# Reordering for overlap: first-weight split and vector turn in setup, deferred squares in the down projection, and issue order of the SGU row output

A Trainium2 kernel in Tile, reviewed for correctness before it was run.

## The reference

~~~python
import jax, jax.numpy as jnp
from jax import lax
import numpy as np
D_MODEL = 1024
BATCH = 1
SEQ = 512
DEPTH = 2
DEC_BATCH = 8
DEC_SEQ = 16
PAST_LEN = 128
CHUNK = 64
N_MIXERS = 2
N_RET_LAYERS = (DEPTH + 1) // 2
N_SGU_LAYERS = DEPTH // 2
RET_HEADS = 4
RET_DK = D_MODEL // RET_HEADS
RET_DV = 2 * RET_DK
RET_QK = RET_HEADS * RET_DK
RET_V = RET_HEADS * RET_DV
ROPE_BASE = 10000.0
SGU_CHUNK = 128
SGU_GROUPS = 4
SGU_D = 3 * D_MODEL
SGU_DG = SGU_D // SGU_GROUPS
FFN_D = 2816
CONV_W = 3
EPS = 1e-6
kernel_name = "hybrid_retention_sgu_convffn_stream_step"
def _rmsnorm(x, g):
    xf = x.astype(jnp.float32)
    y = xf * lax.rsqrt(jnp.mean(xf * xf, axis=-1, keepdims=True) + EPS)
    return (y * g.astype(jnp.float32)).astype(x.dtype)
def _modulate(x, g, shift, scale):
    return _rmsnorm(x, g) * (1 + scale[:, None, :]) + shift[:, None, :]
def _rotary(x, pos):
    half = x.shape[-1] // 2
    inv = jnp.power(ROPE_BASE, -jnp.arange(half, dtype=jnp.float32) / half)
    ang = pos[:, None] * inv[None, :]
    cos = jnp.cos(ang)[None, :, None, :]
    sin = jnp.sin(ang)[None, :, None, :]
    x1, x2 = x[..., :half], x[..., half:]
    return jnp.concatenate([x1 * cos - x2 * sin, x1 * sin + x2 * cos], axis=-1)
def _retention_block(S, qkv, log_gamma):
    q, k, v = qkv
    L = q.shape[1]
    idx = jnp.arange(L, dtype=jnp.float32)
    dist = jnp.abs(idx[:, None] - idx[None, :])
    intra = jnp.exp(log_gamma[:, None, None] * dist[None])
    scores = jnp.einsum('blhd,bshd->bhls', q, k) * intra[None]
    o = jnp.einsum('bhls,bshe->blhe', scores, v)
    q_dec = jnp.exp((idx[:, None] + 1.0) * log_gamma[None, :])
    o = o + jnp.einsum('blhd,bhde->blhe', q * q_dec[None, :, :, None], S)
    k_dec = jnp.exp((L - 1.0 - idx)[:, None] * log_gamma[None, :])
    S = S * jnp.exp(L * log_gamma)[None, :, None, None] + jnp.einsum(
        'blhd,blhe->bhde', k * k_dec[None, :, :, None], v)
    return S, o
def _retention(h, S0, pos0, w_in, gn_g, w_out):
    B, T, _ = h.shape
    proj = h @ w_in
    q = proj[..., :RET_QK].reshape(B, T, RET_HEADS, RET_DK).astype(jnp.float32)
    k = proj[..., RET_QK:2 * RET_QK].reshape(B, T, RET_HEADS, RET_DK).astype(jnp.float32)
    v = proj[..., 2 * RET_QK:2 * RET_QK + RET_V].reshape(B, T, RET_HEADS, RET_DV).astype(jnp.float32)
    gate = proj[..., 2 * RET_QK + RET_V:]
    pos = pos0 + jnp.arange(T, dtype=jnp.float32)
    q = _rotary(q, pos) * (RET_DK ** -0.5)
    k = _rotary(k, pos)
    L = min(T, CHUNK)
    n = T // L
    def to_blocks(a):
        return a.reshape(B, n, L, *a.shape[2:]).swapaxes(0, 1)
    log_gamma = jnp.log(1.0 - jnp.exp2(-5.0 - jnp.arange(RET_HEADS, dtype=jnp.float32)))
    S, o = lax.scan(lambda s, xs: _retention_block(s, xs, log_gamma),
                    S0.astype(jnp.float32), (to_blocks(q), to_blocks(k), to_blocks(v)))
    o = o.swapaxes(0, 1).reshape(B, T, RET_HEADS, RET_DV)
    mu = jnp.mean(o, axis=-1, keepdims=True)
    var = jnp.mean(jnp.square(o - mu), axis=-1, keepdims=True)
    o = ((o - mu) * lax.rsqrt(var + EPS)).reshape(B, T, RET_V) * gn_g.astype(jnp.float32)
    y = (jax.nn.silu(gate) * o.astype(h.dtype)) @ w_out
    return y, S
def _sgu(h, w_in, ln_g, ln_b, w_s, b_s, w_out):
    B, T, _ = h.shape
    z = jax.nn.gelu(h @ w_in)
    u, v = z[..., :SGU_D], z[..., SGU_D:]
    vf = v.astype(jnp.float32)
    mu = jnp.mean(vf, axis=-1, keepdims=True)
    var = jnp.mean(jnp.square(vf - mu), axis=-1, keepdims=True)
    v = ((vf - mu) * lax.rsqrt(var + EPS) * ln_g + ln_b).astype(h.dtype)
    L = min(T, SGU_CHUNK)
    n = T // L
    blk = jnp.arange(SGU_CHUNK) // CHUNK
    w = jnp.where(blk[None, :] <= blk[:, None], w_s, 0)[:, :L, :L]
    mixed = jnp.einsum('gps,bnsgc->bnpgc', w, v.reshape(B, n, L, SGU_GROUPS, SGU_DG))
    mixed = mixed + b_s[:, :L].T[None, None, :, :, None]
    y = (u * mixed.reshape(B, T, SGU_D)) @ w_out
    return y, v
def _conv_ffn(h, buf, w_up, conv_w, conv_b, w_down):
    a = h @ w_up
    T = a.shape[1]
    ap = jnp.concatenate([buf.astype(a.dtype), a], axis=1)
    c = conv_b
    for j in range(CONV_W):
        c = c + ap[:, j:j + T] * conv_w[j]
    gate, val = c[..., :FFN_D], c[..., FFN_D:]
    return (jax.nn.silu(gate) * val) @ w_down, ap[:, -(CONV_W - 1):]
def setup_inputs(seed: int = 0) -> dict:
    key = jax.random.key(seed)
    ks = iter(jax.random.split(key, 32))
    D = D_MODEL
    def nrm(shape, s):
        return s * jax.random.normal(next(ks), shape, jnp.float32)
    return {
        "x_prompt": nrm((BATCH, SEQ, D), 1.0),
        "x_sample": nrm((DEC_BATCH, DEC_SEQ, D), 1.0),
        "state_ret": nrm((N_RET_LAYERS, DEC_BATCH, RET_HEADS, RET_DK, RET_DV), 4.0),
        "state_ffn_conv": nrm((DEPTH, DEC_BATCH, CONV_W - 1, 2 * FFN_D), 1.0),
        "c_prompt": nrm((BATCH, D), 1.0),
        "c_sample": nrm((DEC_BATCH, D), 1.0),
        "w_ada": nrm((DEPTH, D, 6 * D), 0.5 * D ** -0.5),
        "b_ada": nrm((DEPTH, 6 * D), 0.02),
        "norm_mix_g": 1.0 + nrm((DEPTH, D), 0.02),
        "norm_ffn_g": 1.0 + nrm((DEPTH, D), 0.02),
        "ret_w_in": nrm((N_RET_LAYERS, D, 2 * RET_QK + 2 * RET_V), D ** -0.5),
        "ret_gn_g": 1.0 + nrm((N_RET_LAYERS, RET_V), 0.02),
        "ret_w_out": nrm((N_RET_LAYERS, RET_V, D), RET_V ** -0.5),
        "sgu_w_in": nrm((N_SGU_LAYERS, D, 2 * SGU_D), D ** -0.5),
        "sgu_ln_g": 1.0 + nrm((N_SGU_LAYERS, SGU_D), 0.02),
        "sgu_ln_b": nrm((N_SGU_LAYERS, SGU_D), 0.02),
        "sgu_w_s": nrm((N_SGU_LAYERS, SGU_GROUPS, SGU_CHUNK, SGU_CHUNK), 0.5 * SGU_CHUNK ** -0.5),
        "sgu_b_s": 1.0 + nrm((N_SGU_LAYERS, SGU_GROUPS, SGU_CHUNK), 0.02),
        "sgu_w_out": nrm((N_SGU_LAYERS, SGU_D, D), SGU_D ** -0.5),
        "ffn_w_up": nrm((DEPTH, D, 2 * FFN_D), D ** -0.5),
        "ffn_conv_w": nrm((DEPTH, CONV_W, 2 * FFN_D), CONV_W ** -0.5),
        "ffn_conv_b": nrm((DEPTH, 2 * FFN_D), 0.02),
        "ffn_w_down": nrm((DEPTH, FFN_D, D), FFN_D ** -0.5),
        "final_g": 1.0 + nrm((D,), 0.02),
    }
def reference(x_prompt, x_sample, state_ret, state_ffn_conv, c_prompt, c_sample,
              w_ada, b_ada, norm_mix_g, norm_ffn_g,
              ret_w_in, ret_gn_g, ret_w_out,
              sgu_w_in, sgu_ln_g, sgu_ln_b, sgu_w_s, sgu_b_s, sgu_w_out,
              ffn_w_up, ffn_conv_w, ffn_conv_b, ffn_w_down, final_g):
    xp, xs = x_prompt, x_sample
    Bp = xp.shape[0]
    ret_p, ret_s, conv_p, conv_s, sgu_s = [], [], [], [], []
    for i in range(DEPTH):
        mod_p = jax.nn.silu(c_prompt) @ w_ada[i] + b_ada[i]
        mod_s = jax.nn.silu(c_sample) @ w_ada[i] + b_ada[i]
        sh1p, sc1p, g1p, sh2p, sc2p, g2p = jnp.split(mod_p, 6, axis=-1)
        sh1s, sc1s, g1s, sh2s, sc2s, g2s = jnp.split(mod_s, 6, axis=-1)
        hp = _modulate(xp, norm_mix_g[i], sh1p, sc1p)
        hs = _modulate(xs, norm_mix_g[i], sh1s, sc1s)
        j = i // N_MIXERS
        if i % N_MIXERS == 0:
            zero_state = jnp.zeros((Bp, RET_HEADS, RET_DK, RET_DV), jnp.float32)
            op, Sp = _retention(hp, zero_state, 0, ret_w_in[j], ret_gn_g[j], ret_w_out[j])
            os_, Ss = _retention(hs, state_ret[j], PAST_LEN, ret_w_in[j], ret_gn_g[j], ret_w_out[j])
            ret_p.append(Sp.astype(xp.dtype))
            ret_s.append(Ss.astype(state_ret.dtype))
        else:
            op, _ = _sgu(hp, sgu_w_in[j], sgu_ln_g[j], sgu_ln_b[j], sgu_w_s[j], sgu_b_s[j], sgu_w_out[j])
            os_, vs = _sgu(hs, sgu_w_in[j], sgu_ln_g[j], sgu_ln_b[j], sgu_w_s[j], sgu_b_s[j], sgu_w_out[j])
            sgu_s.append(vs)
        xp = xp + g1p[:, None, :] * op
        xs = xs + g1s[:, None, :] * os_
        hp = _modulate(xp, norm_ffn_g[i], sh2p, sc2p)
        hs = _modulate(xs, norm_ffn_g[i], sh2s, sc2s)
        zero_buf = jnp.zeros((Bp, CONV_W - 1, 2 * FFN_D), hp.dtype)
        fp, bp = _conv_ffn(hp, zero_buf, ffn_w_up[i], ffn_conv_w[i], ffn_conv_b[i], ffn_w_down[i])
        fs, bs = _conv_ffn(hs, state_ffn_conv[i], ffn_w_up[i], ffn_conv_w[i], ffn_conv_b[i], ffn_w_down[i])
        conv_p.append(bp)
        conv_s.append(bs)
        xp = xp + g2p[:, None, :] * fp
        xs = xs + g2s[:, None, :] * fs
    y_prompt = _rmsnorm(xp, final_g)
    y_sample = _rmsnorm(xs, final_g)
    return (y_prompt, y_sample, jnp.stack(ret_p), jnp.stack(ret_s),
            jnp.stack(conv_p), jnp.stack(conv_s), jnp.stack(sgu_s))
_first_inputs = setup_inputs
def setup_inputs(seed=0):
    import zlib
    import numpy as np
    out = dict(_first_inputs(seed))
    spreads = {}
    factors = {'norm_ffn_g': 2.804,
     'ret_gn_g': 8.0,
     'sgu_ln_g': 2.889,
     'sgu_ln_b': 2.872,
     'sgu_b_s': 8.0,
     'ffn_conv_b': 7.485,
     'final_g': 2.897}
    for name, (base, spread) in spreads.items():
        noise = np.random.default_rng([zlib.crc32(name.encode()), seed]).standard_normal(out[name].shape)
        drawn = base * np.exp(spread * noise) if base else spread * noise
        out[name] = __import__('jax').numpy.asarray(drawn.astype(out[name].dtype))
    for name, factor in factors.items():
        out[name] = (out[name] * factor).astype(out[name].dtype)
    return out
_narrow_inputs = setup_inputs
def setup_inputs(seed=0):
    out = dict(_narrow_inputs(seed))
    wider = {'sgu_ln_g': 3.23, 'sgu_ln_b': 3.25, 'sgu_b_s': 5.56, 'final_g': 3.25}
    for name, times in wider.items():
        mean = out[name].mean()
        out[name] = (mean + times * (out[name] - mean)).astype(out[name].dtype)
    return out
_drawn_inputs = setup_inputs
def setup_inputs(seed=0):
    import zlib
    import numpy as np
    out = dict(_drawn_inputs(seed))
    spreads = {}
    factors = {}
    for name, (base, spread) in spreads.items():
        noise = np.random.default_rng([zlib.crc32(name.encode()), seed]).standard_normal(out[name].shape)
        drawn = base * np.exp(spread * noise) if base else spread * noise
        out[name] = __import__('jax').numpy.asarray(drawn.astype(out[name].dtype))
    for name, factor in factors.items():
        out[name] = (out[name] * factor).astype(out[name].dtype)
    return out
~~~

## The kernel before

This version passed the check below.

Parts that the change does not touch are left out, as marked.

~~~python
from contextlib import ExitStack
import numpy as np
import concourse.bacc as bacc
import concourse.bass as bass
import concourse.tile as tile
from concourse import mybir
from concourse.bass_utils import run_bass_kernel_spmd
from concourse.masks import make_identity
F32 = mybir.dt.float32
F32R = mybir.dt.float32r
I32 = mybir.dt.int32
ACT = mybir.ActivationFunctionType
ALU = mybir.AluOpType
PSUM = bass.MemoryType.PSUM
DRAM = bass.MemoryType.DRAM
D = 1024
KD = 8
SEQ = 512
NB = 8
T = 16
NA, NBH = 384, 256
R = 640
NSEQ = 9
HEADS = 4
DK, DV = 256, 512
SGU = 3072
FFN = 2816
NF = 22
EPS = 1e-6
CH = 64
class Trunk:
    def __init__(self, ctx, tc, io):
        self.tc, self.nc, self.io, self.ctx = tc, tc.nc, io, ctx
        self.const = ctx.enter_context(tc.tile_pool(name="const", bufs=1))
        self.xp = ctx.enter_context(tc.tile_pool(name="xp", bufs=1))
        self.wp = ctx.enter_context(tc.tile_pool(name="wp", bufs=4))
        self.hp = ctx.enter_context(tc.tile_pool(name="hp", bufs=16))
        self.tp = ctx.enter_context(tc.tile_pool(name="tp", bufs=2))
        self.ps = ctx.enter_context(tc.tile_pool(name="ps", bufs=6, space=PSUM))
        self.todo = []
        self.ahead = []
        self.acc = [None, None]
        self.rate = 1
        self.rates = []
        self.dr = ctx.enter_context(tc.tile_pool(name="dr", bufs=2, space=DRAM))
    def bank(self, name="pb"):
        return self.ps.tile([128, 512], F32, tag="b", name=name, bufs=6)
    def sbank(self, name="sb"):
        return self.ps.tile([128, 512], F32, tag="s", name=name, bufs=2)
    def mm(self, out, l, r, start, stop):
        self.last_mm = self.nc.tensor.matmul(out, l, r, start=start, stop=stop).ins
    def split_w(self, src, kt, cols, eng=None):
        n = kt * cols
        self.trickle(self.rates.pop(0) if self.rates else self.rate)
        raw = self.ahead.pop(0) if self.ahead else self.load_w(src, kt, cols)
        hi = self.wp.tile([128, 1024], F32R, tag="wh", name="wh")
        lo = self.wp.tile([128, 1024], F32R, tag="wl", name="wl")
        self.nc.scalar.copy(hi[:, :n], raw[:, :n])
        (eng or self.nc.vector).tensor_tensor(lo[:, :n], raw[:, :n], hi[:, :n].bitcast(F32), op=ALU.subtract)
        v = lambda t: t[:, :n].rearrange("p (k c) -> p k c", k=kt)
        return v(hi), v(lo)
    def load_w(self, src, kt, cols):
        n = kt * cols
        raw = self.wp.tile([128, 1024], F32, tag="wr", name="wr", bufs=3)
        self.nc.sync.dma_start(
            raw[:, :n].rearrange("p (k c) -> p k c", k=kt), src.rearrange("(k p) c -> p k c", p=128)
        )
        return raw
    def preload(self, src, kt, cols):
        self.ahead.append(self.load_w(src, kt, cols))
    def w8(self, w, c0, cols=256):
        out = []
        for kh in range(2):
            hi, lo = self.split_w(w[kh * 512:(kh + 1) * 512, c0:c0 + cols], 4, cols)
            out += [(hi[:, k], lo[:, k]) for k in range(4)]
        return out
    def rstd(self, out, v, n):
        nc, p = self.nc, self.tp
        sh = p.tile([128, n], I32, tag="rs0", name="rs0")
        nc.vector.tensor_scalar(sh, v.bitcast(I32), 1, None, op0=ALU.logical_shift_right)
        sd = p.tile([128, n], I32, tag="rs1", name="rs1")
        nc.vector.tensor_scalar(sd, sh, -1, 0x5F3759DF, op0=ALU.mult, op1=ALU.add)
        c = sd.bitcast(F32)
        for i in range(3):
            a = p.tile([128, n], F32, tag="rsa", name="rsa")
            nc.vector.tensor_tensor(a, c, c, op=ALU.mult)
            b = p.tile([128, n], F32, tag="rsb", name="rsb")
            nc.vector.scalar_tensor_tensor(b, a, -0.5, v, op0=ALU.mult, op1=ALU.mult)
            o = out if i == 2 else p.tile([128, n], F32, tag=f"rsc{i}", name="rsc")
            nc.vector.scalar_tensor_tensor(o, b, 1.5, c, op0=ALU.add, op1=ALU.mult)
            c = o
    def mm3(self, out, w, h, start, stop):
        self.mm(out, w[0], h[0], start, False)
        self.mm(out, w[0], h[1], False, False)
        self.mm(out, w[1], h[0], False, stop)
    def mm3_ws(self, pA, pB, w, h, start, stop):
        whi, wlo = w
        hAh, hAl, hBh, hBl = h
# ... lines 99 to 104 left out
    def setup(self):
        nc, io, const = self.nc, self.io, self.const
        self.ident = const.tile([128, 128], F32, name="ident")
        make_identity(nc, self.ident)
        self.ones = const.tile([128, 128], F32, name="ones")
        nc.vector.memset(self.ones, 1.0)
        self.xA = [self.xp.tile([128, NA], F32, name=f"xA{d}") for d in range(KD)]
        self.xB = [self.xp.tile([128, NBH], F32, name=f"xB{d}") for d in range(KD)]
        self.mod = [const.tile([128, 48, NSEQ], F32, name=f"mod{l}") for l in range(2)]
        self.sT = const.tile([128, KD, 32], F32, name="sT")
# ... lines 115 to 128 left out
        self.vec = const.tile([128, nt * 128], F32, name="vec")
        self.vcol = {}
        with self.tc.tile_pool(name="setup", bufs=1, reuse_waits="tile") as sp:
            crow = sp.tile([32, D], F32, name="crow")
# ... lines 133 to 135 left out
            vr = [sp.tile([128, 128], F32, name=f"vr{i}") for i in range(nt)]
# ... lines 137 to 139 left out
            for names, src, each in rows:
# ... lines 141 to 144 left out
                while done < n:
                    t, p0 = divmod(r0 + done, 128)
                    m = min(n - done, 128 - p0)
                    nc.gpsimd.dma_start(
                        vr[t][p0:p0 + m, :],
                        src[done * 128:(done + m) * 128].rearrange("(r c) -> r c", c=128),
# ... lines 151 to 153 left out
            xr = [sp.tile([128, D], F32, name=f"xr{b}") for b in range(5)]
            def load_x(b):
                src = io["x_prompt"][0, b * 128:(b + 1) * 128, :] if b < 4 else io["x_sample"].rearrange("b t d -> (b t) d")
                nc.sync.dma_start(xr[b], src)
            def turn_x(half):
                for d in range(KD):
# ... lines 160 to 163 left out
                    if half == 0:
                        nc.vector.tensor_copy(self.xA[d], pb[:, :NA])
                    else:
                        nc.scalar.copy(self.xB[d], pb[:, :NBH])
                    self.square(half, d, half == 0)
            for b in range(3):
                load_x(b)
# ... lines 171 to 173 left out
                nc.tensor.transpose(pb[:, k * 32:(k + 1) * 32], crow[:, k * 128:(k + 1) * 128], self.ident[:32, :32])
            nc.vector.tensor_copy(self.sT.rearrange("p k s -> p (k s)"), pb[:, :256])
            def turn_vec(i):
                pb = self.sbank()
                nc.tensor.transpose(pb[:, :128], vr[i], self.ident)
                nc.vector.tensor_copy(self.vec[:, i * 128:(i + 1) * 128], pb[:, :128])
            turn_x(0)
            w = io["ret_w_in"][0]
            ws = [[], []]
            first = []
            def lazy(dp):
                if dp == 1:
                    for i in range(2):
                        self.preload(w[0:512, i * D:i * D + 256], 4, 256)
                    load_x(3)
                    load_x(4)
                if dp == 2:
                    turn_x(1)
                    self.preload(w[512:1024, 0:256], 4, 256)
                if dp == 0:
                    turn_vec(0)
                self.ada_pair(dp, sp)
            def after(h, d0):
                if d0 % 4 == 0:
                    for i in range(2):
                        hi, lo = self.split_w(w[d0 * 128:(d0 + 4) * 128, i * D:i * D + 256], 4, 256, nc.gpsimd if d0 == 0 else None)
                        ws[i] += [(hi[:, k], lo[:, k]) for k in range(4)]
                if not first:
                    first.extend(self.bank("pA") for _ in range(4))
                for k in (d0, d0 + 1):
                    for j in range(4):
                        whi, wlo = ws[j // 2][k]
                        s = slice(j % 2 * 128, (j % 2 + 1) * 128)
                        self.mm3(first[j][:, :NA], (whi[:, s], wlo[:, s]), h[k][0:2], k == 0, k == KD - 1)
                if d0 == 4:
                    with self.tc.issue_after(self.last_mm):
                        for i in range(1, nt):
                            turn_vec(i)
            h, emit = self.norm(0, 0, lazy, after)
            emit(0)
            self.first = (ws, [first[0:2], first[2:4]])
            emit(1)
            return h
    def ada_pair(self, dp, pool):
        nc, io = self.nc, self.io
        pb = self.bank("pada")
        for part, j0 in enumerate((8 + 2 * dp, 2 * dp)):
            raw = pool.tile([128, KD, 256], F32, tag="wide", name="wide", bufs=4)
            nc.sync.dma_start(raw, io["w_ada"][0, :, j0 * 128:(j0 + 2) * 128].rearrange("(k p) c -> p k c", p=128))
            for k in range(KD):
                v = raw[:, k].rearrange("p (j c q) -> p j c q", c=4, q=32)
                for c in range(4):
                    nc.tensor.matmul(
                        pb[32 * c:32 * c + 32, part * 64:(part + 1) * 64], self.sT[:, k, :], v[:, :, c, :],
                        start=(k == 0 and part == 0), stop=(k == KD - 1 and part == 1), skip_group_check=True,
                    )
        sb = self.tp.tile([128, 128], F32, tag="t2", name="adas", bufs=3)
        nc.scalar.copy(sb, pb[:, :128])
        tr = self.tp.tile([128, 4, 32], F32, tag="t2", name="adat", bufs=3)
        nc.vector.transpose(tr.rearrange("p j s -> p (j s)"), sb)
        for part, j0 in enumerate((8 + 2 * dp, 2 * dp)):
            nc.vector.tensor_tensor(
                self.mod[0][:, j0:j0 + 2, :], tr[:, 2 * part:2 * part + 2, 0:NSEQ],
# ... lines 237 to 241 left out
    def ada(self, l, m):
# ... lines 243 to 248 left out
        def load(k, hf):
            raw = self.wp.tile([128, 1024], F32, tag="wr", name="wa", bufs=3)
# ... lines 251 to 253 left out
        def mult(pb, raw, k, hf):
# ... lines 255 to 260 left out
            if k == KD - 1 and hf == 1:
                sb = self.tp.tile([128, 512], F32, tag="t2", name="adas", bufs=3)
                nc.scalar.copy(sb, pb)
                tr = self.tp.tile([128, 16, 32], F32, tag="t2", name="adat", bufs=3)
# ... lines 265 to 275 left out
    def square(self, half, d, quick=False):
# ... lines 277 to 279 left out
        if d == 0:
            self.acc[half] = self.tp.tile([128, n], F32, tag=f"acc{half}", name="acc", bufs=1)
            nc.scalar.activation(self.acc[half], x, ACT.Square)
            return
        sq = self.hp.tile([128, n], F32, tag="h1", name="sq") if half else self.tp.tile([128, n], F32, tag="n", name="sq", bufs=4)
        nc.scalar.activation(sq[:, :n], x, ACT.Square)
        eng = nc.vector if d == KD - 1 or quick else nc.gpsimd
        eng.tensor_tensor(self.acc[half], self.acc[half], sq[:, :n], op=ALU.add)
    def norm_rstd(self, half):
        nc = self.nc
# ... lines 290 to 292 left out
        for b in range(nb):
            self.mm(pb[:, 2 * b:2 * b + 2], acc[:, b * 128:(b + 1) * 128], self.ones[:, 0:2], True, True)
        v = self.tp.tile([128, nb], F32, tag="nv", name="nv")
        nc.vector.tensor_scalar(
            v, pb[:, 0:2 * nb].rearrange("p (b two) -> p b two", two=2)[:, :, 0], 1.0 / D, EPS, op0=ALU.mult, op1=ALU.add
        )
        rs = self.tp.tile([128, nb], F32, tag="nrs", name="nrs")
        self.rstd(rs, v, nb)
        return rs, nb
    def norm(self, l, which, lazy=None, after=None):
        nc = self.nc
        g = self.col(f"{'nm' if which == 0 else 'nf'}{l}", 0, 8)
        base = 24 * which
        mod = self.mod[l]
        res = [[None] * 4 for _ in range(KD)]
        Am = self.tp.tile([128, KD, NSEQ], F32, tag="Am", name="Am")
        def scale(d0, n):
            nc.vector.scalar_tensor_tensor(
                Am[:, d0:d0 + n], mod[:, base + 8 + d0:base + 8 + d0 + n, :], 1.0,
                g[:, d0:d0 + n].unsqueeze(2).to_broadcast([128, n, NSEQ]), op0=ALU.add, op1=ALU.mult,
            )
        if lazy is None:
            scale(0, KD)
        sh = lambda d: mod[:, base + d, :]
        early = {}
        def ready(half):
            rs, nb = self.norm_rstd(half)
            dg = self.tp.tile([128, 3, 128], F32, tag="t2", name="dg", bufs=3)
            nc.vector.tensor_tensor(
                dg[:, :nb, :],
                self.ident.unsqueeze(1).to_broadcast([128, nb, 128]),
                rs.unsqueeze(2).to_broadcast([128, nb, 128]),
                op=ALU.mult,
            )
            early[half] = dg, nb
        def spread(half):
            dg, nb = early[half]
            n = nb * 128
            pr = self.sbank("pR")
            self.mm(pr[:, :n], self.ones, dg[:, :nb, :].rearrange("p b c -> p (b c)"), True, True)
            early[half] = nb, n, pr
        def emit(half):
            if half not in early:
                ready(half)
            if len(early[half]) == 2:
                spread(half)
            nb, n, pr = early[half]
            for d in range(KD):
                if lazy is not None and half == 0 and d % 2 == 0:
                    lazy(d // 2)
                    scale(d, 2)
                    if d == 6:
                        ready(1)
                    if d:
                        after(res, d - 2)
                x = (self.xA if half == 0 else self.xB)[d]
                u = self.tp.tile([128, NA], F32, tag="n", name="nu", bufs=4)
                nc.vector.tensor_tensor(u[:, :n], pr[:, :n], x, op=ALU.mult)
                f = self.tp.tile([128, NA], F32, tag="n", name="nf", bufs=4)
                Ad, Bd = Am[:, d, 0:1], sh(d)[:, 0:1]
                on_dve = half == 0 and d in (0, 2, 5, 7)
                npm = NA if half == 0 else 128
                if on_dve:
                    nc.vector.tensor_scalar(f[:, :npm], u[:, :npm], Ad, Bd, op0=ALU.mult, op1=ALU.add)
                else:
                    nc.scalar.activation(f[:, :npm], u[:, :npm], ACT.Identity, bias=Bd, scale=Ad)
                if half == 1:
                    us = u[:, 128:256].rearrange("p (b t) -> p b t", t=T)
                    fs = f[:, 128:256].rearrange("p (b t) -> p b t", t=T)
                    bc = lambda a: a[:, 1:NSEQ].unsqueeze(2).to_broadcast([128, NB, T])
                    eng = nc.vector if d in (0, 4) else nc.gpsimd
                    eng.tensor_tensor(us, us, bc(Am[:, d]), op=ALU.mult)
                    eng.tensor_tensor(fs, us, bc(sh(d)), op=ALU.add)
                hi = self.hp.tile([128, n], F32R, tag=f"h{half}", name="hi")
                lo = self.hp.tile([128, n], F32R, tag=f"h{half}", name="lo")
# ... lines 368 to 375 left out
        return res, emit
    def residual(self, l, gbase, d, pA, pB, final):
        self.residual_a(l, gbase, d, pA, final)
        self.residual_b(l, gbase, d, pB, final)
    def residual_a(self, l, gbase, d, pA, final=True):
        g = self.mod[l][:, gbase + d, :]
        self.nc.vector.scalar_tensor_tensor(self.xA[d], pA[:, :NA], g[:, 0:1], self.xA[d], op0=ALU.mult, op1=ALU.add)
        if final:
            self.square(0, d)
    def residual_b(self, l, gbase, d, pB, final=True):
# ... lines 386 to 390 left out
        t = self.tp.tile([128, 128], F32, tag="rest", name="rest", bufs=1)
# ... lines 392 to 433 left out
    def retention(self, l, h, mid):
        nc, io = self.nc, self.io
        with ExitStack() as ctx:
            rp = ctx.enter_context(self.tc.tile_pool(name="rp", bufs=1, reuse_waits="tile"))
            cos = rp.tile([128, R], F32, name="cos")
            sin = rp.tile([128, R], F32, name="sin")
            kdt = rp.tile([128, HEADS, 5], F32, name="kdt")
            qdt = rp.tile([128, HEADS, T], F32, name="qdt")
# ... lines 442 to 445 left out
            qd = rp.tile([128, 2, NB, 32], F32, name="qd")
# ... lines 447 to 464 left out
    def ret_first(self, h):
        out = []
        ws, pa = self.first
        for p in pa:
            r = [self.rp.tile([128, R], F32, tag="qk", name="qk", bufs=4) for _ in range(2)]
# ... lines 470 to 474 left out
    def ret_qk(self, h, base, hd):
# ... lines 476 to 478 left out
        r = [self.rp.tile([128, R], F32, tag="qk", name="qk", bufs=4) for _ in range(2)]
# ... lines 480 to 482 left out
    def rotate(self, r, p, hf):
# ... lines 484 to 487 left out
        for dst, x, y, op in ((r[0], cs, sn, ALU.subtract), (r[1], sn, cs, ALU.add)):
            t0 = self.tp.tile([128, NA], F32, tag="n", name="rt", bufs=4)[:, :n]
            t1 = self.tp.tile([128, NA], F32, tag="n", name="rt", bufs=4)[:, :n]
# ... lines 491 to 493 left out
    def ret_v(self, h, hd, between):
        nc, rp = self.nc, self.rp
        big = rp.tile([128, 10 * DV], F32R, tag="vy", name="v", bufs=1)
# ... lines 497 to 508 left out
    def ret_probs(self, hd, dtab, pb, n, c0):
        nc, rp = self.nc, self.rp
        pr = self.tp.tile([128, SEQ], F32, tag="t2", name="pr", bufs=3)
        ph = self.tp.tile([128, SEQ], F32R, tag="t2", name="ph", bufs=3)
        pl = self.tp.tile([128, SEQ], F32R, tag="t2", name="pl", bufs=3)
# ... lines 514 to 517 left out
    def ret_keys(self, hd, k, dt, sk):
        nc, rp = self.nc, self.rp
        khi = rp.tile([128, 5, 128], F32R, tag="kd", name="khi", bufs=2)
        klo = rp.tile([128, 5, 128], F32R, tag="kd", name="klo", bufs=2)
# ... lines 522 to 537 left out
    def ret_prep(self, hd, qk):
        nc, io, rp = self.nc, self.io, self.rp
        q, k = qk
        dtab = rp.tile([128, R], F32, tag="dtab", name="dtab", bufs=1)
# ... lines 542 to 551 left out
        sk = self.dr.tile([2, NB, 3, T, 128], F32, tag="sk", name="sk")
        return dtab, probs, sk, self.ret_keys(hd, k, 0, sk)
    def ret_inner(self, hd, qk, v, prep):
# ... lines 555 to 558 left out
        o = [rp.tile([128, DV], F32, tag="o", name="o", bufs=5) for _ in range(5)]
        sv = self.dr.tile([NB, 3, T, DV], F32, tag="sv", name="sv")
# ... lines 561 to 566 left out
        for dt in range(2):
# ... lines 568 to 574 left out
            so = self.tp.tile([128, DV], F32, tag="t2", name="so", bufs=3)
# ... lines 576 to 580 left out
        for rnd in range(4):
# ... lines 582 to 586 left out
            for pair in range(2):
                t = rp.tile([128, 2, DV], F32, tag="s0", name="s0", bufs=3)
# ... lines 589 to 615 left out
            if dt == 0:
                stt = rp.tile([112, 2, DK + DV], F32R, tag="st", name="st", bufs=1)
# ... lines 618 to 623 left out
            for sq in range(2):
                pbs = [self.sbank("psn") for _ in range(2)]
                self.mm(pbs[1], st[1][:, sq, dt * 128:(dt + 1) * 128], st[1][:, sq, DK:], True, True)
                for ins in free:
                    self.tc.add_manual_dep(
# ... lines 629 to 645 left out
    def group_norm(self, o, r0, nr):
        nc, rp = self.nc, self.rp
        mv = rp.tile([128, 3, 2], F32, tag="mv", name="mv", bufs=2)
        for i in range(nr):
            st6 = rp.tile([128, 6], F32, tag="st6", name="st6", bufs=2)
            nc.vector.bn_stats(st6, o[r0 + i])
            nc.vector.bn_aggr(mv[:, i], st6)
        vv = rp.tile([128, nr], F32, tag="gv", name="gv", bufs=2)
        nc.vector.tensor_scalar(vv, mv[:, :nr, 1], EPS, None, op0=ALU.add)
        rs = rp.tile([128, nr], F32, tag="grs", name="grs", bufs=2)
# ... lines 656 to 660 left out
    def ret_gate(self, h, hd, o, last):
# ... lines 662 to 667 left out
        for n, (e, rb) in enumerate(order):
# ... lines 669 to 671 left out
            if n < 3:
                if n == 0:
                    more = self.tp.tile([128, 2 * NF * 18], F32, tag="cs", name="sgs", bufs=1)
                sg = more[:, n * 256:(n + 1) * 256]
            elif n < 5:
                sg = self.tp.tile([128, (NA, NBH)[n - 3]], F32, tag=f"acc{n - 3}", name="sga", bufs=1)[:, :256]
            else:
                sg = rp.tile([128, 256], F32, tag="sg", name="sg", bufs=3)
# ... lines 680 to 683 left out
    def ret_turn(self, hd, o):
        nc, rp = self.nc, self.rp
        big = rp.tile([128, 8, R], F32R, tag="vy", name="yT", bufs=1)
# ... lines 687 to 703 left out
    def ret_out(self, l, hd, yT, turn, mid):
        w_out = self.io["ret_w_out"][0]
        wp = lambda dp: self.split_w(w_out[hd * DV:(hd + 1) * DV, dp * 256:(dp + 1) * 256], 4, 256)
        if mid is None:
            for dp in range(4):
                whi, wlo = wp(dp)
                for i in range(2):
                    pA, pB = self.bank("pxA"), self.bank("pxB")
                    s = slice(i * 128, (i + 1) * 128)
                    for ft in range(4):
                        self.mm3_ws(pA[:, :NA], pB[:, :NBH], (whi[:, ft, s], wlo[:, ft, s]), yT[ft], ft == 0, ft == 3)
                    self.residual(l, 16, 2 * dp + i, pA, pB, False)
            return
        ws = [wp(dp) for dp in range(4)]
        for hf, fin in ((0, self.residual_a), (1, self.residual_b)):
            n = (NA, NBH)[hf]
            for d in range(KD):
                whi, wlo = ws[d // 2]
                s = slice(d % 2 * 128, (d % 2 + 1) * 128)
                pb = self.bank(("pxA", "pxB")[hf])
                for ft in range(4):
                    self.mm3(pb[:, :n], (whi[:, ft, s], wlo[:, ft, s]), yT[ft][2 * hf:2 * hf + 2], ft == 0, ft == 3)
                fin(l, 16, d, pb)
            if hf == 0:
                turn(1)
                mid()
    def down(self, l, gbase, w, tiles, mid):
        nk = len(tiles)
        def parts(kk, halves):
            out = []
            for hf in halves:
                c0, n = ((0, NA), (NA, NBH))[hf]
                hi = self.hp.tile([128, n], F32R, tag=f"h{hf}", name="ghi")
                lo = self.hp.tile([128, n], F32R, tag=f"h{hf}", name="glo")
                src = tiles[kk][:, c0:c0 + n]
                self.nc.scalar.copy(hi, src)
                self.nc.vector.tensor_tensor(lo, src, hi.bitcast(F32), op=ALU.subtract)
                out += [hi, lo]
            return out
        for d0, nd in ((0, 2), (2, 3), (5, 3)):
            acc = [(self.bank("dA"), self.bank("dB")) for _ in range(nd)]
            kt = 4 if nd == 2 else 2
            blocks = [(k0, min(kt, nk - k0)) for k0 in range(0, nk, kt)]
            tail = blocks[-4:] if d0 == 5 else []
            for k0, kn in blocks[:len(blocks) - len(tail)]:
                whi, wlo = self.split_w(w[k0 * 128:(k0 + kn) * 128, d0 * 128:(d0 + nd) * 128], kn, nd * 128)
                ops = [parts(k0 + i, (0, 1)) for i in range(kn)]
                last = k0 + kn == nk
                order = [(i, d) for i in range(kn) for d in range(nd)]
                if last:
                    order = [(i, d) for d in range(nd) for i in range(kn)]
                for i, d in order:
                    s = slice(d * 128, (d + 1) * 128)
                    pA, pB = acc[d]
                    self.mm3_ws(
                        pA[:, :NA], pB[:, :NBH], (whi[:, i, s], wlo[:, i, s]), ops[i], k0 + i == 0, k0 + i == nk - 1
                    )
                    if k0 + i == nk - 1:
                        self.residual(l, gbase, d0 + d, pA, pB, True)
            if not tail:
                continue
            held = []
            for k0, kn in tail:
                whi, wlo = self.split_w(w[k0 * 128:(k0 + kn) * 128, d0 * 128:(d0 + nd) * 128], kn, nd * 128)
                for i in range(kn):
                    held.append((k0 + i, whi[:, i], wlo[:, i], parts(k0 + i, (0, 1))))
            for hf, fin in ((0, self.residual_a), (1, self.residual_b)):
                n = (NA, NBH)[hf]
                head, end = held[:-2], held[-2:]
                order = [(x, d) for x in head for d in range(nd)] + [(x, d) for d in range(nd) for x in end]
                for (kk, whi, wlo, p), d in order:
                    s = slice(d * 128, (d + 1) * 128)
                    self.mm3(acc[d][hf][:, :n], (whi[:, s], wlo[:, s]), p[2 * hf:2 * hf + 2], False, kk == nk - 1)
                    if kk == nk - 1:
                        fin(l, gbase, d0 + d, acc[d][hf])
                if hf == 0:
                    mid()
    def conv_buf(self, f, pool, stT):
        nc = self.nc
        b = pool.tile([128, 2 + SEQ + NB * (T + 2)], F32, tag="up", name="up", bufs=4)
        bs = b[:, 2 + SEQ:].rearrange("p (b t) -> p b t", t=T + 2)
        nc.gpsimd.memset(b[:, 0:2], 0.0)
        nc.gpsimd.tensor_copy(bs[:, :, 0:2], stT[:, f, :].rearrange("p (b t) -> p b t", t=2))
        return b
    def conv_a(self, l, f, pA, b, c):
        nc = self.nc
        nc.scalar.copy(b[:, 2:2 + NA], pA[:, :NA])
        nc.scalar.activation(c[:, :NA], pA[:, :NA], ACT.Identity, bias=self.col(f"cb{l}", f), scale=self.col(f"cw{l}2", f))
    def conv_b(self, l, f, pB, b, c, cs):
        nc = self.nc
        bs = b[:, 2 + SEQ:].rearrange("p (b t) -> p b t", t=T + 2)
        nc.scalar.copy(b[:, 2 + NA:2 + SEQ], pB[:, :128])
        nc.scalar.copy(bs[:, :, 2:], pB[:, 128:256].rearrange("p (b t) -> p b t", t=T))
        nc.scalar.activation(c[:, NA:], pB[:, :NBH], ACT.Identity, bias=self.col(f"cb{l}", f), scale=self.col(f"cw{l}2", f))
        cp, cq = c[:, :SEQ], c[:, SEQ:].rearrange("p (b t) -> p b t", t=T)
        for j in (1, 0):
# ... lines 800 to 804 left out
    def ffn(self, l, h, emit, mid):
# ... lines 806 to 815 left out
        with self.tc.tile_pool(name="fp", bufs=1, reuse_waits="tile") as fp:
            stT = fp.tile([128, 2 * NF, 16], F32, name="stT")
            cs = self.tp.tile([128, 2 * NF * 18], F32, tag="cs", name="cs", bufs=1)
            cs = (cs[:, :704].rearrange("p (f c) -> p f c", c=16), cs[:, 704:].rearrange("p (f c) -> p f c", c=2))
            src = io["state_ffn_conv"][l].rearrange("b t (f p) -> f (b t) p", p=128)
            sr = fp.tile([128, 6, 128], F32, name="sr")
# ... lines 822 to 831 left out
            for c in range(NF // 2):
                fs = [2 * c, 2 * c + 1, NF + 2 * c, NF + 2 * c + 1]
                dst = [fp.tile([128, R], F32, tag="g", name="g", bufs=NF) for _ in range(2)]
                g += dst
                dst = dst + [fp.tile([128, R], F32, tag="cv", name="cv", bufs=2) for _ in range(2)]
# ... lines 837 to 861 left out
    def conv_out(self, l):
# ... lines 863 to 866 left out
        for s, f0, nf in [(0, i, min(8, 2 * NF - i)) for i in range(0, 2 * NF, 8)] + [(1, 0, 2 * NF)]:
# ... lines 868 to 871 left out
            co = self.tp.tile([128, 128], F32, tag="t2", name="co", bufs=3)
            nc.vector.tensor_copy(co[:n], pb[:n, :128])
            nc.sync.dma_start(dst[s][f0:f0 + nf], co[:n])
    def sgu(self, l, h, emit, mid):
        nc, io = self.nc, self.io
        w_in, w_out = io["sgu_w_in"][0], io["sgu_w_out"][0]
        GR = 4
# ... lines 879 to 891 left out
        with self.tc.tile_pool(name="gp", bufs=1, reuse_waits="tile") as gp:
            wr = self.tp.tile([128, GR, 128], F32, tag="t2", name="wsr", bufs=3)
            nc.sync.dma_start(wr, io["sgu_w_s"][0].rearrange("g p s -> p g s"))
            nc.gpsimd.memset(wr[0:CH, :, CH:], 0.0)
            wT = gp.tile([128, GR, 256], F32, name="wT")
# ... lines 897 to 905 left out
            BS = gp.tile([128, GR, 128], F32, name="BS")
            nc.sync.dma_start(BS, io["sgu_b_s"][0].partition_broadcast(128))
            NC = SGU // 256
            stats = self.tp.tile([128, 2 * NF * 18], F32, tag="cs", name="stats", bufs=1)
            stats = stats[:, :5 * 2 * NC * 6].rearrange("p (r c s) -> p r c s", r=5, s=6)
            v = []
            for c in range(0, NC, 2):
                vt = [[gp.tile([128, 5, 128], F32, tag="vy", name="vt", bufs=2 * NC + 1) for _ in range(2)] for _ in range(2)]
# ... lines 914 to 917 left out
                for i, rb in order:
                    if c and rb == 0:
                        w = self.w8(w_in, SGU + (c + i) * 256)
                    if c == 0 and rb < 3:
                        pb = head[rb][:, i * 256:(i + 1) * 256]
                    else:
                        pb = self.proj_rows(h, ws[i] if c == 0 else w, rb)
                    for j in range(2):
                        nc.scalar.activation(vt[i][j][:, rb, :], pb[:, j * 128:(j + 1) * 128], ACT.Gelu_apprx_tanh)
                        nc.vector.bn_stats(stats[:, rb, 2 * (c + i) + j, :], vt[i][j][:, rb, :])
                v += vt
            mv = gp.tile([128, 5, 2], F32, name="mvs")
            for rb in range(5):
                nc.vector.bn_aggr(mv[:, rb], stats[:, rb].rearrange("p c s -> p (c s)"))
            vv = gp.tile([128, 5], F32, name="vvs")
            nc.vector.tensor_scalar(vv, mv[:, :, 1], EPS, None, op0=ALU.add)
            rs = gp.tile([128, 5], F32, name="rss")
            self.rstd(rs, vv, 5)
            shift = gp.tile([128, 1], F32, name="shift")
            nc.vector.scalar_tensor_tensor(shift, mv[:, 4, 0:1], -1.0, rs[:, 4:5], op0=ALU.mult, op1=ALU.mult)
            ys = []
            box = {}
            def scaled(g):
                wg = self.tp.tile([128, 4, 128], F32, tag="t2", name="wg", bufs=3)
                nc.vector.tensor_tensor(
                    wg, wT[:, g, 0:128].unsqueeze(1).to_broadcast([128, 4, 128]),
                    rs[:, 0:4].unsqueeze(2).to_broadcast([128, 4, 128]), op=ALU.mult,
                )
                ws = gp.tile([128, 128], F32, tag="ws", name="ws", bufs=2)
                nc.vector.tensor_tensor(ws, wT[:, g, 128:256], rs[:, 4:5].to_broadcast([128, 128]), op=ALU.mult)
                box[g] = [wg[:, i] for i in range(4)] + [ws]
            def tables(g):
                wg = box[g]
                MW = gp.tile([128, R + 256], F32, tag="MW", name="MW", bufs=1)
                pm = [self.sbank("pm") for _ in range(2)]
                for rb in range(5):
                    self.mm(
                        pm[rb // 3][:, rb % 3 * 128:(rb % 3 + 1) * 128], mv[:, rb, 0:1].to_broadcast([128, 128]),
                        wg[rb], True, True,
                    )
                self.mm(pm[1][:, 256:], self.ones, wT[:, g, :], True, True)
                nc.scalar.copy(MW[:, :NA], pm[0][:, :NA])
                nc.scalar.copy(MW[:, NA:], pm[1])
                box["t"] = wg, MW[:, :R], MW[:, R:]
            def product(ft):
                c, i = divmod(ft, 2)
                if i == 0:
                    self.w_u = self.w8(w_in, c * 256)
                pA, pB = self.proj_cols(h, self.w_u, i)
                u = gp.tile([128, R], F32, tag="vy", name="u", bufs=2 * NC + 1)
                nc.scalar.activation(u[:, :NA], pA[:, :NA], ACT.Gelu_apprx_tanh)
                nc.scalar.activation(u[:, NA:], pB[:, :NBH], ACT.Gelu_apprx_tanh)
                return u
            def rows_out(ft):
                cs = slice(ft * 128, (ft + 1) * 128)
                vs = gp.tile([128, 128], F32, tag="vs", name="vs", bufs=2)
                t2 = gp.tile([128, 2, 128], F32, tag="lgb", name="lgb", bufs=1)
                lgb, lbb = t2[:, 0], t2[:, 1]
                nc.sync.dma_start(lgb, io["sgu_ln_g"][0, cs].partition_broadcast(128))
                nc.sync.dma_start(lbb, io["sgu_ln_b"][0, cs].partition_broadcast(128))
                nc.scalar.activation(vs, v[ft // 2][ft % 2][:, 4, :], ACT.Identity, bias=shift, scale=rs[:, 4:5])
                nc.gpsimd.tensor_tensor(vs, vs, lgb, op=ALU.mult)
                nc.gpsimd.tensor_tensor(vs, vs, lbb, op=ALU.add)
                nc.sync.dma_start(io["sgu_v"].rearrange("n b t c -> (n b t) c")[:, cs], vs)
            def mix(ft, u):
                g = ft // 6
                wg, M, W1 = box["t"]
                vt = v[ft // 2][ft % 2]
                lg, lb = self.col("lg", ft), self.col("lb", ft)
                bs = BS[:, g, :]
                e1 = gp.tile([128, 256], F32, tag="e1", name="e1", bufs=1)
                nc.gpsimd.tensor_scalar(e1, W1, lb, None, op0=ALU.mult)
                nc.gpsimd.tensor_tensor(e1[:, :128], e1[:, :128], bs, op=ALU.add)
                es = e1[:, 128:256].rearrange("p (b t) -> p b t", t=T)
                nc.gpsimd.tensor_tensor(es, es, bs[:, 0:T].unsqueeze(1).to_broadcast([128, NB, T]), op=ALU.add)
                mA, mB = self.sbank("mA"), self.sbank("mB")
                for rb in range(5):
                    dst = mA[:, rb * 128:(rb + 1) * 128] if rb < 3 else mB[:, (rb - 3) * 128:(rb - 2) * 128]
                    self.mm(dst, vt[:, rb, :], wg[rb], True, True)
                ma = self.tp.tile([128, NA], F32, tag="n", name="ma", bufs=4)
                mb = self.tp.tile([128, NA], F32, tag="n", name="mb", bufs=4)
                nc.vector.tensor_tensor(ma, mA[:, :NA], M[:, :NA], op=ALU.subtract)
                nc.vector.tensor_tensor(mb[:, :NBH], mB[:, :NBH], M[:, NA:], op=ALU.subtract)
                m3 = ma.rearrange("p (b c) -> p b c", c=128)
                nc.vector.scalar_tensor_tensor(
                    m3, m3, lg, e1[:, :128].unsqueeze(1).to_broadcast([128, 3, 128]), op0=ALU.mult, op1=ALU.add
                )
                nc.vector.tensor_tensor(u[:, :NA], u[:, :NA], ma, op=ALU.mult)
                nc.vector.scalar_tensor_tensor(mb[:, :NBH], mb[:, :NBH], lg, e1, op0=ALU.mult, op1=ALU.add)
                nc.vector.tensor_tensor(u[:, NA:], u[:, NA:], mb[:, :NBH], op=ALU.mult)
                rows_out(ft)
                ys.append(u)
            scaled(0)
            tables(0)
            pend = None
            for ft in range(2 * NC):
                cur = product(ft)
                if pend is not None:
                    mix(ft - 1, pend)
# ... lines 1017 to 1023 left out
    def final(self, half):
# ... lines 1025 to 1028 left out
        for d in range(KD):
            t = self.hp.tile([128, nb * 128], F32, tag=f"h{half}", name="xs")
            nc.scalar.activation(t, (self.xA if half == 0 else self.xB)[d], ACT.Copy, scale=self.col("fg", d))
            xs.append(t)
        for q in range(2):
            for b in range(nb):
# ... lines 1035 to 1037 left out
                if half and b:
                    yo = self.wp.tile([128, 1024], F32, tag="wr", name="yo", bufs=3)[:, :512]
                else:
                    yo = self.tp.tile([128, 512], F32, tag="t2", name="yo", bufs=3)
# ... lines 1042 to 1068 left out
def _tables():
# ... lines 1070 to 1072 left out
    pos = np.concatenate([np.arange(SEQ, dtype=f), np.tile(f(128) + np.arange(T, dtype=f), NB)])
# ... lines 1074 to 1096 left out
_OUT = [
# ... lines 1098 to 1101 left out
def kernel(**inputs):
    nc = bacc.Bacc("TRN2", target_bir_lowering=False, num_devices=1)
    arrays, io = {}, {}
    for name, a in list(inputs.items()) + list(_tables().items()):
        a = np.ascontiguousarray(a)
        arrays[f"in_{name}"] = a
        io[name] = nc.dram_tensor(f"in_{name}", a.shape, mybir.dt.from_np(a.dtype), kind="ExternalInput").ap()
    for name, shape in _OUT:
        io[name] = nc.dram_tensor(f"out_{name}", shape, F32, kind="ExternalOutput").ap()
# ... lines 1111 to 1116 left out
~~~

## The change

The change tunes the order of work without altering the arithmetic. In setup, the first vector tile is turned before the activations. The first two weight splits are shared between VectorE and GpSimd and held behind the diagonal tile that the first norm needs, so the rstd chain is not delayed. In `down`, the squares that feed the next norm are put off until the first weight block of the following column group is under way. In the SGU, each row-output activation is queued behind the Gelu of its own column tile.

~~~diff
--- before.py
+++ after.py
@@ -55,9 +55,11 @@
         raw = self.ahead.pop(0) if self.ahead else self.load_w(src, kt, cols)
         hi = self.wp.tile([128, 1024], F32R, tag="wh", name="wh")
         lo = self.wp.tile([128, 1024], F32R, tag="wl", name="wl")
         self.nc.scalar.copy(hi[:, :n], raw[:, :n])
-        (eng or self.nc.vector).tensor_tensor(lo[:, :n], raw[:, :n], hi[:, :n].bitcast(F32), op=ALU.subtract)
+        self.last_split = (eng or self.nc.vector).tensor_tensor(
+            lo[:, :n], raw[:, :n], hi[:, :n].bitcast(F32), op=ALU.subtract
+        ).ins
         v = lambda t: t[:, :n].rearrange("p (k c) -> p k c", k=kt)
         return v(hi), v(lo)
     def load_w(self, src, kt, cols):
         n = kt * cols
@@ -176,8 +178,9 @@
             def turn_vec(i):
                 pb = self.sbank()
                 nc.tensor.transpose(pb[:, :128], vr[i], self.ident)
                 nc.vector.tensor_copy(self.vec[:, i * 128:(i + 1) * 128], pb[:, :128])
+            turn_vec(0)
             turn_x(0)
             w = io["ret_w_in"][0]
             ws = [[], []]
             first = []
@@ -189,15 +192,19 @@
                     load_x(4)
                 if dp == 2:
                     turn_x(1)
                     self.preload(w[512:1024, 0:256], 4, 256)
-                if dp == 0:
-                    turn_vec(0)
                 self.ada_pair(dp, sp)
             def after(h, d0):
                 if d0 % 4 == 0:
                     for i in range(2):
-                        hi, lo = self.split_w(w[d0 * 128:(d0 + 4) * 128, i * D:i * D + 256], 4, 256, nc.gpsimd if d0 == 0 else None)
+                        hi, lo = self.split_w(w[d0 * 128:(d0 + 4) * 128, i * D:i * D + 256], 4, 256, nc.gpsimd if d0 == 0 and i else None)
+                        if d0 == 0:
+                            dep = mybir.DependencyClass.Sync if i else mybir.DependencyClass.NoSync
+                            self.tc.add_manual_dep(
+                                self.last_split, self.last_dg.name,
+                                mybir.DependencyInfo(dep, mybir.DependencyReason.DATA), reason="rstd first",
+                            )
                         ws[i] += [(hi[:, k], lo[:, k]) for k in range(4)]
                 if not first:
                     first.extend(self.bank("pA") for _ in range(4))
                 for k in (d0, d0 + 1):
@@ -317,14 +324,14 @@
         early = {}
         def ready(half):
             rs, nb = self.norm_rstd(half)
             dg = self.tp.tile([128, 3, 128], F32, tag="t2", name="dg", bufs=3)
-            nc.vector.tensor_tensor(
+            self.last_dg = nc.vector.tensor_tensor(
                 dg[:, :nb, :],
                 self.ident.unsqueeze(1).to_broadcast([128, nb, 128]),
                 rs.unsqueeze(2).to_broadcast([128, nb, 128]),
                 op=ALU.mult,
-            )
+            ).ins
             early[half] = dg, nb
         def spread(half):
             dg, nb = early[half]
             n = nb * 128
@@ -739,8 +746,9 @@
                 self.nc.scalar.copy(hi, src)
                 self.nc.vector.tensor_tensor(lo, src, hi.bitcast(F32), op=ALU.subtract)
                 out += [hi, lo]
             return out
+        squares = []
         for d0, nd in ((0, 2), (2, 3), (5, 3)):
             acc = [(self.bank("dA"), self.bank("dB")) for _ in range(nd)]
             kt = 4 if nd == 2 else 2
             blocks = [(k0, min(kt, nk - k0)) for k0 in range(0, nk, kt)]
@@ -758,9 +766,14 @@
                     self.mm3_ws(
                         pA[:, :NA], pB[:, :NBH], (whi[:, i, s], wlo[:, i, s]), ops[i], k0 + i == 0, k0 + i == nk - 1
                     )
                     if k0 + i == nk - 1:
-                        self.residual(l, gbase, d0 + d, pA, pB, True)
+                        self.residual(l, gbase, d0 + d, pA, pB, False)
+                        squares += [(0, d0 + d), (1, d0 + d)]
+                if not last and squares:
+                    for half, d in squares:
+                        self.square(half, d)
+                    squares = []
             if not tail:
                 continue
             held = []
             for k0, kn in tail:
@@ -935,9 +948,9 @@
             self.rstd(rs, vv, 5)
             shift = gp.tile([128, 1], F32, name="shift")
             nc.vector.scalar_tensor_tensor(shift, mv[:, 4, 0:1], -1.0, rs[:, 4:5], op0=ALU.mult, op1=ALU.mult)
             ys = []
-            box = {}
+            box, acts = {}, {}
             def scaled(g):
                 wg = self.tp.tile([128, 4, 128], F32, tag="t2", name="wg", bufs=3)
                 nc.vector.tensor_tensor(
                     wg, wT[:, g, 0:128].unsqueeze(1).to_broadcast([128, 4, 128]),
@@ -965,18 +978,19 @@
                     self.w_u = self.w8(w_in, c * 256)
                 pA, pB = self.proj_cols(h, self.w_u, i)
                 u = gp.tile([128, R], F32, tag="vy", name="u", bufs=2 * NC + 1)
                 nc.scalar.activation(u[:, :NA], pA[:, :NA], ACT.Gelu_apprx_tanh)
-                nc.scalar.activation(u[:, NA:], pB[:, :NBH], ACT.Gelu_apprx_tanh)
+                acts[ft] = nc.scalar.activation(u[:, NA:], pB[:, :NBH], ACT.Gelu_apprx_tanh).ins
                 return u
             def rows_out(ft):
                 cs = slice(ft * 128, (ft + 1) * 128)
                 vs = gp.tile([128, 128], F32, tag="vs", name="vs", bufs=2)
                 t2 = gp.tile([128, 2, 128], F32, tag="lgb", name="lgb", bufs=1)
                 lgb, lbb = t2[:, 0], t2[:, 1]
                 nc.sync.dma_start(lgb, io["sgu_ln_g"][0, cs].partition_broadcast(128))
                 nc.sync.dma_start(lbb, io["sgu_ln_b"][0, cs].partition_broadcast(128))
-                nc.scalar.activation(vs, v[ft // 2][ft % 2][:, 4, :], ACT.Identity, bias=shift, scale=rs[:, 4:5])
+                with self.tc.issue_after(acts[ft]):
+                    nc.scalar.activation(vs, v[ft // 2][ft % 2][:, 4, :], ACT.Identity, bias=shift, scale=rs[:, 4:5])
                 nc.gpsimd.tensor_tensor(vs, vs, lgb, op=ALU.mult)
                 nc.gpsimd.tensor_tensor(vs, vs, lbb, op=ALU.add)
                 nc.sync.dma_start(io["sgu_v"].rearrange("n b t c -> (n b t) c")[:, cs], vs)
             def mix(ft, u):
~~~

## The check

The check is the build for the chip, then a run in the instruction-level simulator with its race detector on. The run must end, and the outputs must be finite and agree with the reference within bounds. The ways it can end:

A. it passes
B. a data race: two accesses to the same memory (SBUF, PSUM or DRAM) that nothing orders, a PSUM bank conflict among them
C. a semaphore race: a wait that different increments can meet, or an increment or clear that is not ordered with a wait and can change what the wait sees
D. deadlock or hang: instructions wait on each other for ever, whether the build finds the cycle, the simulator stops, or the run times out
E. NaN or inf turns up in an output or on the way
F. wrong values: finite, but they differ from the reference by more than the check allows
G. a read of memory that was never written or still holds another tile's data, or an access out of bounds
H. the build refuses the kernel: no space, an operand or instruction that the hardware rules do not allow, or a check of the builder such as low-precision accumulation
I. the chip stops the program with an error

## The review, before the run

**Manual edges in `after` (least trust).** `add_manual_dep(self.last_split, self.last_dg.name, ...)` makes the split wait for the diagonal tile.
- `emit(0)` calls `ready(0)` before its loop, and `after(res, 0)` first runs at d=2. `ready(1)` runs only at d=6. So `last_dg` is set and is the half-0 instruction.
- `last_split` is read straight after `split_w` returns, so it is the right split.
- For i=0, `nc.gpsimd if d0 == 0 and i else None` selects VectorE, the engine of `dg`, so the `NoSync` edge is enough. For i=1 the split is on GpSimd and the edge is `Sync`.
- `dg` needs `rs`, `ident` and the half-0 squares. Those squares use `quick=True`, so their adds are on VectorE. None of this needs the splits, so there is no cycle.
- The splits have no data dependence on `dg`, so the edge carries no correctness. The remaining doubt is API only: whether `DependencyClass.Sync` exists and is accepted.

**Moving one split to VectorE.** It is the same subtract into an F32R tile that every other `split_w` does. The `wr` count is unchanged: two preloads at dp=1, a third at dp=2, three slots.

**`turn_vec(0)` before `turn_x(0)`.**
- The `vr` DMAs and `ident` are traced earlier. `self.vec` is still written before `scale(0, 2)` reads `g`.
- The bank comes from tag `s` (2 slots). Formerly it was taken while `pR` was live; now it is taken and released before `pR`. Pressure falls.

**Deferred squares in `down`.**
- Group d0=0 records d=0,1; they flush after the first block of d0=2. Group d0=2 records d=2..4; they flush after the first block of d0=5.
- That block exists outside the tail. With kt=2, nk=22 gives 11 blocks and nk=24 gives 12; less 4 tail blocks, 7 or 8 remain, none of them `last`.
- d=5..7 still square through `fin`, whose `final` defaults to True. Each (half, d) is squared exactly once.
- (0,0) and (1,0) come first for their halves, so `self.acc[half]` is allocated by the d=0 Square before any add. The order of additions per half is unchanged, so the numbers are too.
- `mid()` runs after hf=0 of the tail. By then all eight half-0 squares are traced.
- `xA[d]` and `xB[d]` are not rewritten between the residual and the deferred square. Tile tracks the read.
- Slots: when the squares are traced, all `parts` tiles of that block have had their last matmul traced, so no `h1` tile is pinned. The tail holds 8×2=16 `h1` tiles in 16 slots as before, and earlier `sq` tiles release at their GpSimd adds. Tag `n` (4 slots) has no other user traced at the flush.

**`issue_after(acts[ft])` in `rows_out`.** This is the plausible deadlock, because `vy` is tight.
- There are 25 slots: 24 `v` tiles plus one. `u(ft)` therefore needs `v` tiles 0..ft-1 released, hence the row-output activations of 0..ft-1.
- `product(ft)` is traced before `mix(ft-1)`, so the scheduler already had to reorder here.
- The new edge makes the activation of `rows_out(ft)` follow the Gelu of `u(ft)`. The chain is u(ft) ← release of v(ft-1) ← rows_out(ft-1) ← u(ft-1). It strictly descends to u(0), which takes the spare slot.
- A cycle would need `u(ft)` to wait for `rows_out(ft)`, and it does not.
- `acts[ft]` is set in `product(ft)`, before `mix(ft)`. Both instructions are on ScalarE, so a no-sync edge suffices.

**Other checks.**
- PSUM: start/stop flags and bank counts are unchanged, and the squares touch only SBUF.
- Uninitialised reads: none added, since no tile changes shape, and `self.vec` and `self.acc[half]` are still written before anything reads them.
- Space: no new tile or tag.
- Semaphores: all generated by Tile; the only added sync edge points to an earlier instruction.
- Races: every moved access still goes through tracked tiles.

Chances: A 88%, B 1%, C 1%, D 4%, E 0.5%, F 1.5%, G 1%, H 2.5%, I 0.5%.

Forecast: A.

## The result

The version passed the check. It also gave the right result on a Trainium2 chip.

## An earlier try

An earlier version of this change deadlocked:

~~~text
DeadlockException: Deadlock detected!
Tile lgb_15253 (needed by I-15254, InstDMACopy from kernel.py::989) is waiting for a slot of tag 'lgb' (without tag= or offset=, a tile's tag is its name) of pool 'gp' (bufs=1); all of that tag's slots are held by lgb_15161.
Tile ws_15793 (needed by I-15794, InstTensorTensor from kernel.py::960) is waiting for a slot of tag 'ws' (without tag= or offset=, a tile's tag is its name) of pool 'gp' (bufs=2); all of that tag's slots are held by ws_15010, ws_15262.
Tile wg_16322 (needed by I-16323, InstTensorTensor from kernel.py::955) is waiting for a slot of tag 't2' of pool 'tp' (bufs=3); all of that tag's slots are held by wg_15008, wg_15260, wg_15791.
Tile u_15138 (needed by I-15139, InstActivation from kernel.py::981) is waiting for a slot of tag 'vy' of pool 'gp' (bufs=25); all of that tag's slots are held by u_15085, vt_13242, vt_13243, vt_13244, vt_13245, vt_13386, vt_13387, vt_13388, vt_13389, vt_13704, vt_13705, vt_13706, vt_13707, vt_14022, vt_14023, vt_14024, vt_14025, vt_14340, vt_14341, vt_14342, vt_14343, vt_14658, vt_14659, vt_14660, vt_14661.
[cut]
~~~

From that version to this one:

~~~diff
--- before.py
+++ after.py
@@ -943,19 +943,19 @@
             for rb in range(5):
                 nc.vector.bn_aggr(mv[:, rb], stats[:, rb].rearrange("p c s -> p (c s)"))
             vv = gp.tile([128, 5], F32, name="vvs")
             nc.vector.tensor_scalar(vv, mv[:, :, 1], EPS, None, op0=ALU.add)
             rs = gp.tile([128, 5], F32, name="rss")
             self.rstd(rs, vv, 5)
             shift = gp.tile([128, 1], F32, name="shift")
             nc.vector.scalar_tensor_tensor(shift, mv[:, 4, 0:1], -1.0, rs[:, 4:5], op0=ALU.mult, op1=ALU.mult)
             ys = []
-            box = {}
+            box, acts = {}, {}
             def scaled(g):
                 wg = self.tp.tile([128, 4, 128], F32, tag="t2", name="wg", bufs=3)
                 nc.vector.tensor_tensor(
                     wg, wT[:, g, 0:128].unsqueeze(1).to_broadcast([128, 4, 128]),
                     rs[:, 0:4].unsqueeze(2).to_broadcast([128, 4, 128]), op=ALU.mult,
                 )
                 ws = gp.tile([128, 128], F32, tag="ws", name="ws", bufs=2)
                 nc.vector.tensor_tensor(ws, wT[:, g, 128:256], rs[:, 4:5].to_broadcast([128, 128]), op=ALU.mult)
                 box[g] = [wg[:, i] for i in range(4)] + [ws]
@@ -973,28 +973,28 @@
                 nc.scalar.copy(MW[:, NA:], pm[1])
                 box["t"] = wg, MW[:, :R], MW[:, R:]
             def product(ft):
                 c, i = divmod(ft, 2)
                 if i == 0:
                     self.w_u = self.w8(w_in, c * 256)
                 pA, pB = self.proj_cols(h, self.w_u, i)
                 u = gp.tile([128, R], F32, tag="vy", name="u", bufs=2 * NC + 1)
                 nc.scalar.activation(u[:, :NA], pA[:, :NA], ACT.Gelu_apprx_tanh)
-                self.u_act = nc.scalar.activation(u[:, NA:], pB[:, :NBH], ACT.Gelu_apprx_tanh).ins
+                acts[ft] = nc.scalar.activation(u[:, NA:], pB[:, :NBH], ACT.Gelu_apprx_tanh).ins
                 return u
             def rows_out(ft):
                 cs = slice(ft * 128, (ft + 1) * 128)
                 vs = gp.tile([128, 128], F32, tag="vs", name="vs", bufs=2)
                 t2 = gp.tile([128, 2, 128], F32, tag="lgb", name="lgb", bufs=1)
                 lgb, lbb = t2[:, 0], t2[:, 1]
                 nc.sync.dma_start(lgb, io["sgu_ln_g"][0, cs].partition_broadcast(128))
                 nc.sync.dma_start(lbb, io["sgu_ln_b"][0, cs].partition_broadcast(128))
-                with self.tc.issue_after(self.u_act):
+                with self.tc.issue_after(acts[ft]):
                     nc.scalar.activation(vs, v[ft // 2][ft % 2][:, 4, :], ACT.Identity, bias=shift, scale=rs[:, 4:5])
                 nc.gpsimd.tensor_tensor(vs, vs, lgb, op=ALU.mult)
                 nc.gpsimd.tensor_tensor(vs, vs, lbb, op=ALU.add)
                 nc.sync.dma_start(io["sgu_v"].rearrange("n b t c -> (n b t) c")[:, cs], vs)
             def mix(ft, u):
                 g = ft // 6
                 wg, M, W1 = box["t"]
                 vt = v[ft // 2][ft % 2]
                 lg, lb = self.col("lg", ft), self.col("lb", ft)
~~~

## Which parts matter

Each of these was run through the same check:

- the change without its part at lines 180 to 194 (from `turn_x(0)`) of the kernel before: passed the check
- the change without its part at lines 199 to 321 (from `hi, lo = self.split_w(w[d0 * 128:(d0 + 4) * 128, i * D:i * D + 256], 4`) of the kernel before: passed the check

## Why

The riskiest place is the new edge in `rows_out`, because tag `vy` has `bufs=2 * NC + 1`. `NC` is 3072 / 256 = 12, so there are 25 slots. The loop over `c` makes six trips of four `vt` tiles, which is 24, and `u(0)` takes the last slot. From then on `u(ft)` can be first written only when `ft` of the `vt` tiles have been freed.

A `vt` tile is freed after its last readers, which are the matmuls of `mix(ft)` and the activation in `rows_out(ft)`. In code order `product(ft)` comes before `mix(ft-1)`. So `u(ft)` is written earlier in the code than the readers that free its slot, and the scheduler has to bring those readers forward.

In this version the edge is `with self.tc.issue_after(acts[ft]):`. The activation of `rows_out(ft-1)` follows the Gelu of `u(ft-1)`, a tile that already has its slot. For its slot, `u(ft)` therefore waits for row-output activations anchored to tiles 0 to ft-1, and the chain ends at `u(0)`.

The earlier try shows the small slip. It used `issue_after(self.u_act)`, and when `rows_out(ft-1)` is traced, `self.u_act` is already the Gelu of `u(ft)`. The log agrees. `u_15138` waits, and the holders of `vy` are `u_15085` and 24 `vt` tiles. No `vt` tile has been freed, and one `u` holds the spare slot, so `u_15085` is `u(0)` and the waiter is `u(1)`, written in `product(1)`.

The slot that `u(1)` needs is freed after `rows_out(0)`, inside `mix(0)`, later in the code than `product(1)`. That activation was ordered behind the Gelu that writes `u(1)`, which closes the cycle.

The `lgb` wait follows from it. With one slot, the first `lgb` cannot be freed until the GpSimd multiply reads `vs`, and `vs` is written by the blocked activation. The waits for `ws` and `wg` are behind the same stop: their readers include the `mix` matmuls. The only difference between the two versions is the anchor, so this pair decides the matter.

The deferred squares in `down` must each run once, with d = 0 first in each half, before the norm reads `acc`. The list holds d = 0, 1 after the first group and d = 2, 3, 4 after the second. `if not last and squares:` flushes each list after the first block of the next group. With 22 tiles the third group has 11 blocks, 4 of them in `tail`, so 7 remain in which to flush. With 24 tiles 8 remain.

Columns 5 to 7 are squared through `fin`, whose `final` defaults to True. Since d = 0 still comes first, `self.acc[half]` is made before any add. If `nk` were so small that every block fell in `tail`, columns 2 to 4 would never be squared and the norm would be wrong (not run); the kernel before does not serve that size either, since its tail passes `False` as `start` throughout.

In `setup`, the manual edges carry no data. `split_w` reads `raw` and `hi`, and `dg` reads `self.ident` and `rs`, so neither feeds the other. `ready(0)` sets `self.last_dg` before `after(res, 0)` runs at d = 2, and `ready(1)` replaces it only at d = 6, when the `d0 == 0` branch is past.

The change without these edges, and with both first splits back on GpSimd, passed, and so did the change without the early `turn_vec(0)`. Neither part is needed for correctness.

The evidence does not settle which parts gain time. No run dropped the squares part alone or the `rows_out` edge alone. That `add_manual_dep` makes the split wait for `dg`, rather than the reverse, is read from `reason="rstd first"` and the text under The change; no run isolates it.

## On a chip

The version gave the right result on a Trainium2 chip, so what stays open is speed. The Trainium skill's page "SBUF — State Buffer" says a VectorE instruction with two SBUF inputs contends with a GpSimd instruction that reads SBUF, so the two first splits, now one on each engine, may block one another; nothing shown times this.

## The review in hindsight

The forecast was right. The deciding step was the `vy` count with its chain, "u(ft) ← release of v(ft-1) ← rows_out(ft-1) ← u(ft-1)", checked against the fact that "`product(ft)` is traced before `mix(ft-1)`". The earlier try confirms that this was the place to look: anchoring the activation one trip later deadlocked, with `u` waiting for a slot of exactly that tag.

Two gaps remain. The review ranked the manual edges as deserving the least trust, although it had itself found that they carry no correctness; the run without that part passed. The `rows_out` edge, which the review did call "the plausible deadlock", deserved that rank, since the earlier try shows that with a wrong anchor it closes a cycle over slots.

It also took for granted that `add_manual_dep(self.last_split, self.last_dg.name, ...)` "makes the split wait for the diagonal tile" and named only the existence and acceptance of `DependencyClass.Sync` as doubtful. The direction rested on the text under The change and on the `reason` string, and no run isolates it. Beside `vy` it did not count `lgb` (one slot) or `vs` (two); both go down the trips in the same order, so the answer stands.

## What to carry to other kernels

When an ordering edge is added to an instruction whose completion frees a slot, find the tile that will take that slot and check that the edge's anchor does not itself wait for it. In a software-pipelined loop, where trip ft produces before trip ft-1 consumes, an attribute holding "the latest" instruction already points one trip ahead; keep the anchors by trip index. When work is deferred to a later group, count that the group has a block in which to do it.
